# A change to a kernel

A Trainium2 kernel in Tile. Each change is traced through the code before it is run; then its result is given, and at the end why.

## The inputs

From the reference program:

~~~python
D_MODEL = 1024
BATCH = 1
SEQ = 256
DEPTH = 2
D_MIX = D_MODEL
CONV_DIM = D_MIX // 4
CONV_K = 3
MLA_HEADS = 8
MLA_NOPE = 64
MLA_ROPE = 32
MLA_V = 64
MLA_Q_RANK = 384
MLA_KV_RANK = 256
LRU_DIM = D_MIX // 4
LRU_BLOCKS = 4
LRU_BW = LRU_DIM // LRU_BLOCKS
LRU_CONV_K = 4
LRU_C = 8.0
ROPE_THETA = 10000.0
Q_BLOCK = 128
D_FF = 3584
N_EXPERTS = 8
TOP_K = 2
N_DENSE = (DEPTH + 1) // 2
N_MOE = DEPTH // 2
DN_ALPHA = (2.0 * DEPTH) ** 0.25
DN_BETA = (8.0 * DEPTH) ** -0.25
LN_EPS = 1e-5
RMS_EPS = 1e-6
IN_SPLITS = (CONV_DIM, CONV_DIM, CONV_DIM, MLA_Q_RANK, MLA_KV_RANK, MLA_ROPE, LRU_DIM, LRU_DIM)
D_IN = sum(IN_SPLITS)
MIX_SPLITS = (CONV_DIM, MLA_HEADS * MLA_V, LRU_DIM)
kernel_name = "hymba_style_conv_mla_rglru_moe_encoder"
~~~

The reference program's inputs, by name, type and shape:

~~~text
x: float32 [1, 256, 1024]
ln_in_g: float32 [1024]
ln_in_b: float32 [1024]
w_in: float32 [2, 1024, 1952]
conv_w: float32 [2, 3, 256]
q_norm_g: float32 [2, 384]
w_uq: float32 [2, 384, 768]
kv_norm_g: float32 [2, 256]
w_ukv: float32 [2, 256, 1024]
lru_conv_w: float32 [2, 4, 256]
lru_conv_b: float32 [2, 256]
lru_wa: float32 [2, 2, 4, 64, 64]
lru_ba: float32 [2, 2, 256]
lru_wi: float32 [2, 2, 4, 64, 64]
lru_bi: float32 [2, 2, 256]
lru_lam: float32 [2, 2, 256]
mix_norm_g: float32 [2, 1024]
w_out: float32 [2, 1024, 1024]
ln1_g: float32 [2, 1024]
ln1_b: float32 [2, 1024]
dense_w_gate: float32 [1, 1024, 3584]
dense_w_up: float32 [1, 1024, 3584]
dense_w_down: float32 [1, 3584, 1024]
moe_w_router: float32 [1, 1024, 8]
moe_w_gate: float32 [1, 8, 1024, 3584]
moe_w_up: float32 [1, 8, 1024, 3584]
moe_w_down: float32 [1, 8, 3584, 1024]
ln2_g: float32 [2, 1024]
ln2_b: float32 [2, 1024]
~~~

## The kernel

This version passes the check below. Parts that the changes do not touch are left out, as marked.

~~~python
from contextlib import ExitStack
import numpy as np
import concourse.bass as bass
import concourse.tile as tile
from concourse import mybir
from concourse._compat import with_exitstack
from concourse.masks import make_identity
F32 = mybir.dt.float32
F32R = mybir.dt.float32r
I32 = mybir.dt.int32
AF = mybir.ActivationFunctionType
OP = mybir.AluOpType
AX = mybir.AxisListType
P = 128
D = 1024
S = 256
NB = S // P
DC = D // P
HEADS = 8
EXPERTS = 8
FB = 7
ALPHA = 4.0 ** 0.25
LN_EPS = 1e-5
RMS_EPS = 1e-6
# ... lines 25 to 30 stand in the diff
RING = 8
PIECES = 4
class Pair:
    def __init__(self, hi, lo):
        self.hi, self.lo = hi, lo
    def __getitem__(self, key):
        return Pair(self.hi[key], self.lo[key] if self.lo is not None else None)
@with_exitstack
def hybrid_encoder_kernel(ctx, tc, x_in, pp_in, lnr_in, tab_in, wa_in, wm_in, out):
    nc = tc.nc
    V, A, G, T = nc.vector, nc.scalar, nc.gpsimd, nc.tensor
    consts = ctx.enter_context(tc.tile_pool(name="consts", bufs=1))
    ring = ctx.enter_context(tc.tile_pool(name="ring", bufs=RING))
    pieces = ctx.enter_context(tc.tile_pool(name="pieces", bufs=PIECES))
    state = ctx.enter_context(tc.tile_pool(name="state", bufs=1))
    small = ctx.enter_context(tc.tile_pool(name="small", bufs=4))
    psum = ctx.enter_context(tc.tile_pool(name="psum", bufs=8, space=bass.MemoryType.PSUM))
    def mm(dst, lhsT, rhs, start, stop):
        if isinstance(lhsT, Pair):
            terms = [(lhsT.hi, rhs.hi)]
            if rhs.lo is not None:
                terms.append((lhsT.hi, rhs.lo))
            if lhsT.lo is not None:
                terms.append((lhsT.lo, rhs.hi))
        else:
            terms = [(lhsT, rhs)]
        for i, (a, b) in enumerate(terms):
            T.matmul(dst, lhsT=a, rhs=b, start=start and i == 0,
                     stop=stop and i == len(terms) - 1, skip_group_check=True)
    def bank(name):
# ... lines 61 to 67 stand in the diff
            cursor[1] = ring.tile([P, TILE], F32, name="w", tag="w")
# ... lines 69 to 81 stand in the diff
        nc.sync.dma_start(out=t, in_=x_in[b * P:(b + 1) * P, :])
# ... lines 83 to 114 stand in the diff
        V.tensor_scalar_add(ve, mv[:, 1:2], LN_EPS)
# ... lines 116 to 122 stand in the diff
        banks = [bank("xTp") for _ in range(4)]
        for b in range(NB):
            for q in range(4):
                for k in range(2):
                    c = 2 * q + k
                    T.transpose(banks[q][:, k * S + b * P:k * S + (b + 1) * P],
                                xs[b][:, c * P:(c + 1) * P], ident)
        for q in range(4):
            dh = hi[:, 2 * q:2 * q + 2, :].rearrange("p c t -> p (c t)")
            dl = lo[:, 2 * q:2 * q + 2, :].rearrange("p c t -> p (c t)")
            A.copy(dh, banks[q])
            V.tensor_tensor(dl, banks[q], dh.bitcast(F32), op=OP.subtract)
        return Pair(hi, lo)
    cdec = consts.tile([P, 8], F32, name="cdec")
    hbias = consts.tile([P, 2, 8], F32, name="hbias")
    def decay_consts():
        lam = consts.tile([P, 8], F32, name="lam")
        for l in range(2):
            o = l * PP_L
            V.tensor_scalar_mul(hbias[:, l, :], pp[:, o + PP_BA:o + PP_BA + 8], 0.5)
            V.tensor_scalar_mul(lam[:, 4 * l:4 * l + 4], pp[:, o + PP_LAM:o + PP_LAM + 4], -1.0)
        na = consts.tile([P, 8], F32, name="nabs")
        V.tensor_scalar_mul(na, lam, -1.0)
        V.tensor_tensor(na, na, lam, op=OP.min)
        base = consts.tile([P, 1], F32, name="ebase")
        V.memset(base, float(np.e))
        t = consts.tile([P, 8], F32, name="texp")
        G.tensor_tensor(t, base.to_broadcast([P, 8]), na, op=OP.pow)
        s = consts.tile([P, 8], F32, name="sat")
        V.tensor_scalar_add(s, t, 2.0)
        V.reciprocal(s, s)
        V.tensor_tensor(s, s, t, op=OP.mult)
        z = consts.tile([P, 8], F32, name="zat")
        V.tensor_tensor(z, s, s, op=OP.mult)
        acc = consts.tile([P, 8], F32, name="accat")
        V.tensor_scalar_mul(acc, z, 1.0 / 17.0)
        for k in (15, 13, 11, 9, 7, 5, 3):
            V.scalar_tensor_tensor(acc, acc, 1.0 / k, z, op0=OP.add, op1=OP.mult)
        V.scalar_tensor_tensor(acc, acc, 1.0, s, op0=OP.add, op1=OP.mult)
        V.tensor_scalar(lam, lam, 0.0, 2.0, op0=OP.max, op1=OP.mult)
        V.scalar_tensor_tensor(cdec, acc, 4.0, lam, op0=OP.mult, op1=OP.add)
    def rms_scale(sqs, n, name):
        pb = bank("rms_" + name)
        for b in range(NB):
            for i, s in enumerate(sqs):
                T.matmul(pb[:, b * P:(b + 1) * P], lhsT=s[:, b * P:(b + 1) * P], rhs=ones,
                         start=b == 0 and i == 0, stop=i == len(sqs) - 1, skip_group_check=True)
        ve = small.tile([P, NB], F32, name="rve", tag="rve")
        V.tensor_scalar(ve, pb[:, 0:NB * P:P], 1.0 / n, RMS_EPS, op0=OP.mult, op1=OP.add)
        rstd = small.tile([P, NB], F32, name="rrs_" + name, tag="rrs_" + name, bufs=1)
        G.tensor_tensor(rstd, ve, mhalf.to_broadcast([P, NB]), op=OP.pow)
        return rstd
    def bcast_cols(rstd, name):
        pb = bank("bc_" + name)
        for b in range(NB):
            T.matmul(pb[:, b * P:(b + 1) * P], lhsT=rstd[:, b:b + 1].to_broadcast([P, P]), rhs=ident,
                     start=b == 0, stop=True, skip_group_check=True)
        return pb[:, 0:S]
    def mixer(l, xT):
        o = l * PP_L
        def col(i):
            return pp[:, o + i:o + i + 1]
        with tc.tile_pool(name=f"mix{l}", bufs=1) as mx:
            def tmp(name, shape=(P, 512), tag="t", bufs=10):
                return mx.tile(list(shape), F32, name=name, tag=tag, bufs=bufs)
# ... lines 188 to 195 stand in the diff
                pr = half(name)
                A.activation(pr.hi, src, AF.Copy, scale=g)
                V.scalar_tensor_tensor(pr.lo, src, g, pr.hi.bitcast(F32), op0=OP.mult, op1=OP.subtract)
                return pr
            def square(name, src):
# ... lines 201 to 227 stand in the diff
            xc = tmp("xc", tag="xc", bufs=1)
# ... lines 229 to 283 stand in the diff
                    for i in range(2):
                        g0 = ((d * 2 + kind) * 2 + i) * P
                        T.matmul(pg[:, i * S:(i + 1) * S], lhsT=wgate[:, g0:g0 + P], rhs=xc[:, i * S:(i + 1) * S],
                                 start=i == 0, stop=True, skip_group_check=True)
                    t = tmp(f"th{kind}")
                    for i in range(2):
                        A.activation(t[:, i * S:(i + 1) * S], pg[:, i * S:(i + 1) * S], AF.Tanh,
                                     scale=0.5, bias=hbias[:, l, kind * 4 + d * 2 + i:kind * 4 + d * 2 + i + 1])
                    th.append(t)
                s = th[0]
                for i in range(2):
                    c = cdec[:, 4 * l + 2 * d + i:4 * l + 2 * d + i + 1]
# ... lines 296 to 317 stand in the diff
                            V.tensor_tensor_scan(h[:, sl], r[:, sl], u[:, sl], 0.0, op0=OP.mult, op1=OP.add)
# ... lines 319 to 332 stand in the diff
                    V.scalar_tensor_tensor(yi, yi, col(PP_MG + m0 + i), rb, op0=OP.mult, op1=OP.mult)
                    pr = half("yn")
                    A.copy(pr.hi, yi)
# ... lines 336 to 342 stand in the diff
                    T.matmul(ps[:, b * S:(b + 1) * S], lhsT=qs[h][:, b * P:(b + 1) * P], rhs=kt[:, h, :],
# ... lines 344 to 359 stand in the diff
                for j in range(NB):
                    for b in range(NB):
                        T.transpose(pt[:, j * S + b * P:j * S + (b + 1) * P],
                                    pe[:, b * S + j * P:b * S + (j + 1) * P], ident)
                pT = tmp("pT", tag="pT", bufs=2)
                A.copy(pT, pt)
                pTs[h] = pT
            yms, msq, po = [], [], [None]
            def values(h):
                k = h % 2
                if k == 0:
                    po[0] = bank("po")
                pT = pTs.pop(h)
                for j in range(NB):
                    T.matmul(po[0][64 * k:64 * k + 64, 0:S], lhsT=vt[:, j, h * 64:(h + 1) * 64],
                             rhs=pT[:, j * S:(j + 1) * S], start=j == 0, stop=j == NB - 1,
                             skip_group_check=True)
# ... lines 377 to 461 stand in the diff
                    mm(acc[b][k], hs[n][:, b * P:(b + 1) * P], ds[n][:, k * 512:(k + 1) * 512], first, last)
# ... lines 463 to 474 stand in the diff
                hp = fp.tile([P, 2, S], F32R, name="hp", tag="hp", bufs=5)
# ... lines 476 to 492 stand in the diff
            G.iota(iota, pattern=[[1, P]], base=0, channel_multiplier=0, allow_small_or_imprecise_dtypes=True)
            tri = mp.tile([P, P], F32, name="tri", bufs=1)
            G.affine_select(tri, ones, pattern=[[1, P]], base=0, channel_multiplier=-1,
                            compare_op=OP.is_gt, fill=0.0)
            lowm = mp.tile([P, 8, 8], F32, name="lowm", bufs=1)
            G.affine_select(lowm, ones[:, 0:64].rearrange("p (a b) -> p a b", a=8), pattern=[[1, 8], [-1, 8]],
                            base=0, channel_multiplier=0, compare_op=OP.is_gt, fill=0.0)
            xh, xl = [], []
            for b in range(NB):
                h = mp.tile([P, D], F32R, name=f"xh{b}", bufs=1)
                A.copy(h, xs[b])
                lo = mp.tile([P, D], F32R, name=f"xl{b}", bufs=1)
                V.tensor_tensor(lo, xs[b], h.bitcast(F32), op=OP.subtract)
                xh.append(h)
                xl.append(lo)
# ... lines 508 to 511 left out
            V.tensor_tensor(rwl, rw, rwh.bitcast(F32), op=OP.subtract)
            rwp = Pair(rwh, rwl)
            plg = bank("plg")
            for c in range(DC):
                mm(plg[0:EXPERTS, 0:S], rwp[:, c * EXPERTS:(c + 1) * EXPERTS], xT[:, c, :], c == 0, c == DC - 1)
# ... lines 517 to 526 left out
            nm = mp.tile([P, NB], F32, name="rnm", bufs=1)
# ... lines 528 to 530 left out
            for b in range(NB):
# ... lines 532 to 546 left out
                sm = mp.tile([P, 1], F32, name="rsm")
# ... lines 548 to 577 left out
            def gather(pair, shift):
# ... lines 579 to 585 left out
                for q in range(4):
# ... lines 587 to 595 left out
                    pv = pb.rearrange("p (c e s) -> p c e s", c=2, e=2)
# ... lines 597 to 618 left out
            def scatter(ohT, gs, py):
                y = state.tile([P, 2, D], F32R, name="y", tag="xT_hi")
                for k in range(2):
                    sl = slice(k * 512, (k + 1) * 512)
# ... lines 623 to 625 left out
                for b in range(NB):
                    for k in range(2):
                        sl = slice(k * 512, (k + 1) * 512)
# ... lines 629 to 632 left out
            def experts(shift):
# ... lines 634 to 641 left out
                for e in range(EXPERTS):
                    xg = work[e][0]
                    for fb in range(FB):
                        pgu = []
                        hp = None
                        for i in range(2):
                            pb = bank("gu")
                            for q in range(4):
                                w = piece()
                                for k in range(2):
                                    c = 2 * q + k
                                    mm(pb, xg[:, c, :], w[:, k * 512:(k + 1) * 512], c == 0, c == DC - 1)
                            pgu.append(pb)
                            if i == 0 and last is not None:
                                hp = turn(last[0])
                        h = mp.tile([P, 512], F32, name="h", tag="h", bufs=2)
                        A.activation(h, pgu[0], AF.Silu)
                        V.tensor_tensor(h, h, pgu[1], op=OP.mult)
                        if last is not None:
                            finish(hp, *last[1:])
                        if fb == 3 and e % 2 == 1 and e + 1 < EXPERTS:
                            work[e + 1], work[e + 2] = gather((e + 1, e + 2), shift)
                        if fb == 0:
                            py = [bank(f"py{k}") for k in range(2)]
# ... lines 666 to 668 left out
            cnt = nc.values_load(flag[0:1, 0:1], min_val=0, max_val=S,
                                 skip_runtime_bounds_check_because="at most every token is counted")
            with tc.If(cnt > P):
                stream.extend((wm_in, i) for i in range(wm_in.shape[0]))
                experts(P)
            for b in range(NB):
# ... lines 675 to 692 stand in the diff
def _moe_order():
    order, late = [], []
    for e in range(EXPERTS):
        for b in range(FB):
            order += [(e, b, i, q) for i in range(2) for q in range(4)]
# ... lines 698 to 700 left out
def _pack(x, ln_in_g, ln_in_b, w_in, conv_w, q_norm_g, w_uq, kv_norm_g, w_ukv, lru_conv_w, lru_conv_b,
          lru_wa, lru_ba, lru_wi, lru_bi, lru_lam, mix_norm_g, w_out, ln1_g, ln1_b, dense_w_gate,
          dense_w_up, dense_w_down, moe_w_router, moe_w_gate, moe_w_up, moe_w_down, ln2_g, ln2_b):
    f = np.float32
    def cols(v):
        return np.asarray(v).reshape(-1, P).T
# ... lines 707 to 710 left out
    pp.append(np.asarray(moe_w_router)[0].reshape(DC, P, EXPERTS).transpose(1, 0, 2).reshape(P, -1))
    pp = np.concatenate(pp, axis=1)
    lnr = np.stack([ln_in_g, ln_in_b, ln1_g[0], ln1_b[0], ln2_g[0], ln2_b[0],
                    ln1_g[1], ln1_b[1], ln2_g[1], ln2_b[1]])
    pos = np.arange(S, dtype=f)
    inv = (f(10000.0) ** (-np.arange(0, 32, 2, dtype=f) / f(32))).astype(f)
    ang = (pos[:, None] * inv[None, :]).astype(f)
# ... lines 718 to 727 stand in the diff
        n = w.shape[1] // P
        return w.reshape(DC, P, n, P).transpose(2, 1, 0, 3).reshape(n, P, PIECE)
    def moving(w):
        return w.reshape(-1, P, D)
    def tiles(ps):
        a = np.stack(ps)
        return a.reshape(-1, 2, P, PIECE).transpose(0, 2, 1, 3).reshape(-1, P, TILE)
    def pad(a):
        return np.concatenate([a, np.zeros((P, PIECE - a.shape[1]), f)], axis=1)
    def mixer_pieces(l):
        w = np.asarray(w_in[l])
        kr = w[:, 1408:1440]
        z = np.concatenate([w[:, 768:1408], kr, swapped(kr), np.zeros((D, 64), f), w[:, 1696:1952],
                            w[:, 1440:1696], w[:, 0:768]], axis=1)
        z = stationary(z)
        uq = np.asarray(w_uq[l]).reshape(384, HEADS, 96)
        uq = np.concatenate([uq, swapped(uq[..., 64:96])], axis=-1)
        uq = uq.reshape(3, P, 4, 2, P).transpose(2, 1, 3, 0, 4).reshape(4, P, 768)
        ukv = np.asarray(w_ukv[l]).reshape(256, HEADS, 128)
        uk = ukv[..., 0:64].reshape(2, P, 4, P).transpose(1, 2, 0, 3).reshape(P, 1024)
        uv = ukv[..., 64:128].reshape(2, P, 512).transpose(1, 0, 2).reshape(P, 1024)
        gates = np.zeros((P, 2, 2, 2, P), f)
        for d in range(2):
            for k, src in enumerate((lru_wa, lru_wi)):
                for n in range(4):
# ... lines 753 to 760 stand in the diff
    ffn = []
    for n in range(FB * 4):
        ffn += [wg[n], wu[n]] + ([wd[n - 1]] if n else [])
    ffn.append(wd[-1])
    wa = tiles(mixer_pieces(0) + ffn + mixer_pieces(1))
    wm = np.empty((EXPERTS * FB * 12, P, PIECE), f)
    order = _moe_order()
    where = {k: i for i, k in enumerate(order)}
    for i, w in enumerate((moe_w_gate, moe_w_up)):
        w = np.asarray(w)[0].reshape(EXPERTS, 4, 2, P, FB, 512)
        for e in range(EXPERTS):
            for b in range(FB):
                for q in range(4):
                    wm[where[e, b, i, q]].reshape(P, 2, 512)[...] = w[e, q, :, :, b].transpose(1, 0, 2)
    w = np.asarray(moe_w_down)[0].reshape(EXPERTS, FB, 4, P, D)
    for e in range(EXPERTS):
        for b in range(FB):
            for q in range(4):
                wm[where[e, b, 2, q]] = w[e, b, q]
    wm = wm.reshape(-1, 2, P, PIECE).transpose(0, 2, 1, 3).reshape(-1, P, TILE)
    return {"x": np.asarray(x).reshape(S, D), "pp": pp, "lnr": lnr, "tab": tab, "wa": wa,
            "wm": wm}
def kernel(**inputs):
# ... lines 784 to 788 left out
    for name, a in _pack(**{k: np.asarray(v) for k, v in inputs.items()}).items():
        a = np.ascontiguousarray(a)
        arrays[f"in_{name}_dram"] = a
        args.append(nc.dram_tensor(f"in_{name}_dram", a.shape, mybir.dt.from_np(a.dtype), kind="ExternalInput").ap())
    args.append(nc.dram_tensor("out_0_dram", (1, S, D), F32, kind="ExternalOutput").ap()[0])
# ... lines 794 to 797 left out
~~~

## The check

Each version is built for the chip and then run in the instruction-level simulator with its race detector on. The run must end, and the outputs must be finite and agree with the reference within bounds. A version can fail by a data race, a semaphore race, a deadlock, NaN or inf, wrong values, a read of memory that it has not written, or a refusal by the build. The simulator fills memory that was never written with NaN and refuses most reads of bytes that still belong to an earlier tile. Tile gives a tile its slot at its first write; tiles of one tag take their slots in the order in which the code first writes them, while other ready work may be reordered; a deadlock over slots is found when the kernel is built. The race detector takes semaphore waits and drains, with what follows from them, as order. Queue order serves between TensorE's matmuls and transposes, except in the row-tile case below; on another engine it does not order a compute instruction's write after an earlier compute instruction's read, whatever the distance. It also counts as data races, when nothing orders them, two engines on one PSUM bank and 32-partition quadrant, reads included; two matmuls from different row tiles of one tiling mode into one bank and quadrant; and two Pool instructions in which different Q7 cores both read or both write the same 16 partitions, the cores being counted from each operand's start partition. A wait on an engine's compute instruction covers its earlier compute instructions. Most reads of SBUF or PSUM bytes last written under another tensor's name are refused, padding included.

## Change 1, to the kernel above

~~~diff
--- before.py
+++ after.py
@@ -25,6 +25,7 @@
 TILE = 2048
 PIECE = 1024
 PP_CONVW, PP_QG, PP_KVG, PP_LCW, PP_LCB = 0, 6, 9, 11, 19
+MIX_KINDS = [PIECE] * 4 + [0] + [PIECE] * 8 + [768] * 2 + [PIECE] * 2 + [768] + [PIECE] * 2 + [768] + [PIECE] * 10
 PP_BA, PP_BI, PP_LAM, PP_MG, PP_L = 21, 25, 29, 33, 41
 PP_ROUTER = 2 * PP_L
 PP_N = PP_ROUTER + DC * EXPERTS
@@ -61,7 +62,9 @@
         return psum.tile([P, 512], F32, name=name, tag="bank")
     stream = [(wa_in, i) for i in range(wa_in.shape[0])] + [(wm_in, i) for i in range(wm_in.shape[0])]
     cursor = [0, None]
-    def raw_piece():
+    ready = []
+    kinds = MIX_KINDS + [PIECE] * (12 * FB) + MIX_KINDS
+    def load_piece():
         i, k = divmod(cursor[0], TILE // PIECE)
         if k == 0:
             src, j = stream[i]
@@ -69,13 +72,26 @@
             nc.sync.dma_start(out=cursor[1], in_=src[j])
         cursor[0] += 1
         return cursor[1][:, k * PIECE:(k + 1) * PIECE]
-    def piece(n=PIECE):
-        src = raw_piece()[:, :n]
-        hi = pieces.tile([P, PIECE], F32R, name="hi", tag="hi")
-        lo = pieces.tile([P, PIECE], F32R, name="lo", tag="lo")
-        A.copy(hi[:, :n], src)
-        V.tensor_tensor(lo[:, :n], src, hi[:, :n].bitcast(F32), op=OP.subtract)
-        return Pair(hi, lo)
+    def ahead(n, lo_engine=None):
+        while len(ready) < n:
+            kind = kinds[cursor[0]] if cursor[0] < len(kinds) else PIECE
+            src = load_piece()
+            if kind == 0:
+                ready.append(src)
+                continue
+            hi = pieces.tile([P, PIECE], F32R, name="hi", tag="hi")
+            lo = pieces.tile([P, PIECE], F32R, name="lo", tag="lo")
+            A.copy(hi[:, :kind], src[:, :kind])
+            (lo_engine or V).tensor_tensor(lo[:, :kind], src[:, :kind], hi[:, :kind].bitcast(F32), op=OP.subtract)
+            ready.append(Pair(hi, lo))
+    def take(look=PIECES - 1):
+        if not ready:
+            ahead(1)
+        w = ready.pop(0)
+        ahead(look)
+        return w
+    def piece():
+        return take(0)
     xs = []
     for b in range(NB):
         t = state.tile([P, D], F32, name=f"x{b}")
@@ -83,32 +99,33 @@
         xs.append(t)
     lnp = ctx.enter_context(tc.tile_pool(name="lnp", bufs=1))
     rows = {}
-    def load_rows(i):
+    def load_rows(i, eng=nc.gpsimd):
         for j in range(2):
             t = lnp.tile([P, D], F32, name=f"lnrow{j}")
             src = lnr_in[2 * i + j:2 * i + j + 1, :]
-            nc.sync.dma_start(out=t, in_=src.to_broadcast([P, D]))
+            eng.dma_start(out=t, in_=src.to_broadcast([P, D]))
             rows[i, j] = t
-    load_rows(0)
+    load_rows(0, nc.sync)
     pp = consts.tile([P, PP_N], F32, name="pp")
     nc.sync.dma_start(out=pp, in_=pp_in)
-    tab = consts.tile([P, 512], F32, name="tab")
+    tab = consts.tile([P, 2 * S + P], F32, name="tab")
     ident = consts.tile([P, P], F32, name="ident")
     make_identity(nc, ident)
     ones = consts.tile([P, P], F32, name="ones")
     G.memset(ones, 1.0)
     mhalf = consts.tile([P, 1], F32, name="mhalf")
     G.memset(mhalf, -0.5)
-    fold = consts.tile([64, P], F32, name="fold")
-    G.memset(fold, 0.0)
-    for r in range(2):
-        for c in range(2):
-            V.tensor_copy(fold[32 * r:32 * r + 32, 64 + 32 * c:96 + 32 * c],
-                          ident[32 * r:32 * r + 32, 32 * r:32 * r + 32])
-    def layer_norm(b, r, i):
+    def layer_norm(b, r, i, adds=()):
         stats = small.tile([P, 2, 6], F32, name="stats", tag="stats")
         for h in range(2):
-            V.bn_stats(stats[:, h, :], r[:, h * 512:(h + 1) * 512])
+            sl = slice(h * 512, (h + 1) * 512)
+            for src, scale, k in adds:
+                if k == h:
+                    if scale is None:
+                        V.scalar_tensor_tensor(r[:, sl], r[:, sl], ALPHA, src, op0=OP.mult, op1=OP.add)
+                    else:
+                        V.scalar_tensor_tensor(r[:, sl], src, scale, r[:, sl], op0=OP.mult, op1=OP.add)
+            V.bn_stats(stats[:, h, :], r[:, sl])
         mv = small.tile([P, 2], F32, name="mv", tag="mv")
         V.bn_aggr(mv, stats)
         ve = small.tile([P, 1], F32, name="ve", tag="ve")
@@ -116,7 +133,9 @@
         rstd = small.tile([P, 1], F32, name="rstd", tag="rstd")
         G.tensor_tensor(rstd, ve, mhalf, op=OP.pow)
         V.scalar_tensor_tensor(r, r, mv[:, 0:1], rows[i, 0], op0=OP.subtract, op1=OP.mult)
-        V.scalar_tensor_tensor(xs[b], r, rstd, rows[i, 1], op0=OP.mult, op1=OP.add)
+        for h in range(2):
+            sl = slice(h * 512, (h + 1) * 512)
+            V.scalar_tensor_tensor(xs[b][:, sl], r[:, sl], rstd, rows[i, 1][:, sl], op0=OP.mult, op1=OP.add)
     def transpose_x():
         hi = state.tile([P, DC, S], F32R, name="xT_hi", tag="xT_hi")
         lo = state.tile([P, DC, S], F32R, name="xT_lo", tag="xT_lo")
@@ -188,8 +207,13 @@
             def half(name):
                 t = mx.tile([P, 2, S], F32R, name=name, tag="half", bufs=8)
                 return Pair(t[:, 0, :], t[:, 1, :])
+            later = []
+            def tick(n=1):
+                for _ in range(n):
+                    if later:
+                        later.pop(0)()
             def zgroup(dst, m=P, start=True):
-                w = piece(PIECE)
+                w = take()
                 for c in range(DC):
                     mm(dst, w[:, c * P:c * P + m], xT[:, c, :], start and c == 0, c == DC - 1)
             def scaled_pair(name, src, g):
@@ -201,27 +225,6 @@
                 s = tmp(name, (P, S), tag="sq", bufs=5)
                 A.activation(s, src, AF.Square)
                 return s
-            cq, qsq, ckv, kvsq = [], [], [], []
-            for i in range(3):
-                pz = bank("zq")
-                zgroup(pz[:, 0:S])
-                cq.append(scaled_pair(f"cq{i}", pz[:, 0:S], col(PP_QG + i)))
-                qsq.append(square(f"qsq{i}", pz[:, 0:S]))
-            for i in range(2):
-                pz = bank("zkv")
-                zgroup(pz[:, 0:S])
-                ckv.append(scaled_pair(f"ckv{i}", pz[:, 0:S], col(PP_KVG + i)))
-                kvsq.append(square(f"kvsq{i}", pz[:, 0:S]))
-                if i == 0:
-                    rq = rms_scale(qsq, 384, "q")
-            kt = mx.tile([P, HEADS, S], F32, name="kt")
-            pz = bank("zkr")
-            zgroup(pz[0:64, 0:S], m=64)
-            kr = tmp("kr", (64, S), tag="kr", bufs=1)
-            V.tensor_tensor(kr, pz[0:64, 0:S], tab[0:64, S:2 * S], op=OP.mult)
-            rkv = rms_scale(kvsq, 256, "kv")
-            tq = tmp("tq", (P, S), tag="tq", bufs=1)
-            V.tensor_tensor(tq, bcast_cols(rq, "q"), tab[:, 0:S], op=OP.mult)
             lxp = tmp("lxp", (P, 2, S + 3), tag="lxp", bufs=1)
             G.memset(lxp[:, :, 0:1], 0.0)
             G.memset(lxp[:, :, S + 1:S + 3], 0.0)
@@ -229,55 +232,28 @@
             pz = bank("zlx")
             for i in range(2):
                 zgroup(pz[:, i * S:(i + 1) * S], start=i == 0)
-                if i == 0:
-                    pk = bank("krot")
-                    T.matmul(pk[:, 0:S], lhsT=fold, rhs=kr, start=True, stop=True)
-                    krow = pk[64:128, None, 0:S].to_broadcast([64, 4, S])
-                    A.copy(kt[64:128, 0:4, :], krow)
-                    V.tensor_copy(kt[64:128, 4:8, :], krow)
-                    rkb = tmp("rkb", (P, S), tag="rkb", bufs=1)
-                    V.tensor_copy(rkb, bcast_cols(rkv, "kv"))
             A.copy(lxp[:, :, 1:S + 1], pz.rearrange("p (c t) -> p c t", c=2))
+            if l == 0:
+                decay_consts()
             for i in range(2):
                 d = xc[:, i * S:(i + 1) * S]
                 V.tensor_scalar(d, lxp[:, i, 0:S], col(PP_LCW + i), col(PP_LCB + i), op0=OP.mult, op1=OP.add)
                 for j in range(1, 4):
                     V.scalar_tensor_tensor(d, lxp[:, i, j:j + S], col(PP_LCW + 2 * j + i), d,
                                            op0=OP.mult, op1=OP.add)
-            w = piece()
-            for hp in range(4):
-                pk = bank("pk")
-                for c in range(2):
-                    mm(pk[:, 0:S], w[:, (hp * 2 + c) * P:(hp * 2 + c + 1) * P], ckv[c], c == 0, c == 1)
-                for k in range(2):
-                    V.tensor_tensor(kt[0:64, 2 * hp + k, :], pk[64 * k:64 * k + 64, 0:S],
-                                    rkb[64 * k:64 * k + 64, :], op=OP.mult)
-            vt = mx.tile([P, NB, 512], F32, name="vt")
-            w = piece()
-            for b in range(NB):
-                pv = bank("pv")
-                for c in range(2):
-                    mm(pv, ckv[c][:, b * P:(b + 1) * P], w[:, c * 512:(c + 1) * 512], c == 0, c == 1)
-                A.activation(vt[:, b, :], pv, AF.Copy, scale=rkv[:, b:b + 1])
-            wgate = raw_piece()
-            qs, uqw = {}, {}
-            def make_q(h):
-                if h >= HEADS:
-                    return
-                if h % 2 == 0:
-                    uqw[h // 2] = piece(768)
-                w = uqw[h // 2]
-                pq = bank("pq")
-                for c in range(3):
-                    k = (h % 2) * 3 + c
-                    mm(pq[:, 0:S], w[:, k * P:(k + 1) * P], cq[c], c == 0, c == 2)
-                q = tmp("q", (P, S), tag="q", bufs=3)
-                V.tensor_tensor(q, pq[:, 0:S], tq, op=OP.mult)
-                qs[h] = q
-            make_q(0)
-            make_q(1)
+            cq, qsq, ckv, kvsq = [], [], [], []
+            def zq(i):
+                pz = bank("zq")
+                zgroup(pz[:, 0:S])
+                cq.append(scaled_pair(f"cq{i}", pz[:, 0:S], col(PP_QG + i)))
+                qsq.append(square(f"qsq{i}", pz[:, 0:S]))
+            def zkv(i):
+                pz = bank("zkv")
+                zgroup(pz[:, 0:S])
+                ckv.append(scaled_pair(f"ckv{i}", pz[:, 0:S], col(PP_KVG + i)))
+                kvsq.append(square(f"kvsq{i}", pz[:, 0:S]))
             ss, us, rs = [], [], []
-            for d in range(2):
+            def gates(d, wgate):
                 th = []
                 for kind in range(2):
                     pg = bank("pg")
@@ -296,22 +272,23 @@
                     A.activation(s[:, i * S:(i + 1) * S], s[:, i * S:(i + 1) * S], AF.Tanh, scale=c, bias=c)
                 r = tmp("r")
                 G.tensor_scalar(r, s, 1.0, None, op0=OP.add)
+                G.tensor_scalar(s, s, 1e-30, None, op0=OP.max)
                 ss.append(s)
                 us.append(th[1])
                 rs.append(r)
-            def recurrence():
-                hs = []
-                for d in range(2):
-                    V.tensor_scalar_max(ss[d], ss[d], 1e-30)
-                    A.activation(ss[d], ss[d], AF.Sqrt)
-                for d in range(2):
+            hsum = []
+            def queue_recurrence():
+                def inv(d, i):
+                    sl = slice(i * S, (i + 1) * S)
+                    V.reciprocal(rs[d][:, sl], rs[d][:, sl])
+                def gate_input(d):
                     s, u, r = ss[d], us[d], rs[d]
-                    V.reciprocal(r, r)
+                    V.scalar_tensor_tensor(u, u, 1.0, xc, op0=OP.add, op1=OP.mult)
                     G.tensor_tensor(s, s, r, op=OP.mult)
-                    V.scalar_tensor_tensor(u, u, 1.0, xc, op0=OP.add, op1=OP.mult)
                     G.tensor_tensor(u, u, s, op=OP.mult)
                     G.tensor_scalar(r, r, 2.0, -1.0, op0=OP.mult, op1=OP.add)
-                    h = s
+                def scan(d):
+                    u, r, h = us[d], rs[d], ss[d]
                     for i in range(2):
                         sl = slice(i * S, (i + 1) * S)
                         if d == 0:
@@ -319,14 +296,124 @@
                         else:
                             V.tensor_tensor_scan(h[:, sl][:, ::-1], r[:, sl][:, ::-1], u[:, sl][:, ::-1], 0.0,
                                                  op0=OP.mult, op1=OP.add)
-                    hs.append(h)
-                G.tensor_tensor(hs[0], hs[0], hs[1], op=OP.add)
-                return hs[0]
-            def group_norm(y, m0, name):
+                def total():
+                    G.tensor_tensor(ss[0], ss[0], ss[1], op=OP.add)
+                    hsum.append(ss[0])
+                for d in range(2):
+                    for i in range(2):
+                        later.append(lambda d=d, i=i: inv(d, i))
+                    later.append(lambda d=d: gate_input(d))
+                later.append(lambda: None)
+                later.append(lambda: scan(0))
+                later.append(lambda: scan(1))
+                later.append(total)
+            zq(0)
+            zq(1)
+            wgate = take()
+            gates(0, wgate)
+            zq(2)
+            gates(1, wgate)
+            for d in range(2):
+                A.activation(ss[d], ss[d], AF.Sqrt)
+            queue_recurrence()
+            zkv(0)
+            tick()
+            rq = rms_scale(qsq, 384, "q")
+            zkv(1)
+            tick()
+            pz = bank("zkr")
+            zgroup(pz[0:64, 0:S], m=64)
+            kr = tmp("kr", (64, S), tag="kr", bufs=1)
+            V.tensor_tensor(kr, pz[0:64, 0:S], tab[0:64, S:2 * S], op=OP.mult)
+            tq = tmp("tq", (P, S), tag="tq", bufs=1)
+            V.tensor_tensor(tq, bcast_cols(rq, "q"), tab[:, 0:S], op=OP.mult)
+            rkv = rms_scale(kvsq, 256, "kv")
+            tick()
+            vt = mx.tile([P, NB, 512], F32, name="vt")
+            w = take()
+            for b in range(NB):
+                pv = bank("pv")
+                for c in range(2):
+                    mm(pv, ckv[c][:, b * P:(b + 1) * P], w[:, c * 512:(c + 1) * 512], c == 0, c == 1)
+                A.activation(vt[:, b, :], pv, AF.Copy, scale=rkv[:, b:b + 1])
+            rkb = tmp("rkb", (P, S), tag="rkb", bufs=1)
+            V.tensor_copy(rkb, bcast_cols(rkv, "kv"))
+            kt = mx.tile([P, HEADS, S], F32, name="kt")
+            pk = bank("krot")
+            T.matmul(pk[:, 0:S], lhsT=tab[0:64, 2 * S:2 * S + P], rhs=kr, start=True, stop=True)
+            krow = pk[64:128, None, 0:S].to_broadcast([64, 4, S])
+            A.copy(kt[64:128, 0:4, :], krow)
+            A.copy(kt[64:128, 4:8, :], krow)
+            tick()
+            w = take()
+            for hp in range(4):
+                pk = bank("pk")
+                for c in range(2):
+                    mm(pk[:, 0:S], w[:, (hp * 2 + c) * P:(hp * 2 + c + 1) * P], ckv[c], c == 0, c == 1)
+                for k in range(2):
+                    V.tensor_tensor(kt[0:64, 2 * hp + k, :], pk[64 * k:64 * k + 64, 0:S],
+                                    rkb[64 * k:64 * k + 64, :], op=OP.mult)
+            tick()
+            qs = {}
+            def make_q(h0):
+                w = take()
+                for h in (h0, h0 + 1):
+                    pq = bank("pq")
+                    for c in range(3):
+                        k = (h % 2) * 3 + c
+                        mm(pq[:, 0:S], w[:, k * P:(k + 1) * P], cq[c], c == 0, c == 2)
+                    q = tmp("q", (P, S), tag="q", bufs=4)
+                    V.tensor_tensor(q, pq[:, 0:S], tq, op=OP.mult)
+                    qs[h] = q
+            gl = {}
+            zb = [None]
+            def filler(i):
+                if i % 2 == 0:
+                    zb[0] = bank("zf")
+                pz = zb[0]
+                zgroup(pz[:, (i % 2) * S:(i % 2 + 1) * S], start=i % 2 == 0)
+                if i == 1:
+                    gl["cc"] = tmp("cc")
+                    A.copy(gl["cc"], pz)
+                elif i == 3:
+                    up = tmp("up", (P, 2, S + 2), tag="up", bufs=1)
+                    G.memset(up[:, :, 0:1], 0.0)
+                    G.memset(up[:, :, S + 1:S + 2], 0.0)
+                    V.tensor_tensor(up[:, :, 1:S + 1], pz.rearrange("p (c t) -> p c t", c=2),
+                                    gl["cc"].rearrange("p (c t) -> p c t", c=2), op=OP.mult)
+                    yc = gl["yc"] = tmp("yc")
+                    def taps(c):
+                        d = yc[:, c * S:(c + 1) * S]
+                        V.tensor_scalar(d, up[:, c, 0:S], col(PP_CONVW + c), None, op0=OP.mult)
+                        for j in range(1, 3):
+                            V.scalar_tensor_tensor(d, up[:, c, j:j + S], col(PP_CONVW + 2 * j + c), d,
+                                                   op0=OP.mult, op1=OP.add)
+                    later.append(lambda: taps(0))
+                    later.append(lambda: taps(1))
+                elif i == 5:
+                    gl["cb"] = tmp("cb")
+                    A.copy(gl["cb"], pz)
+                    G.tensor_tensor(gl["yc"], gl["yc"], gl["cb"], op=OP.mult)
+                    group_square("c", gl["yc"])
+                elif i == 7:
+                    gx2 = tmp("gx2")
+                    A.activation(gx2, pz, AF.Square)
+                    gh = tmp("gh")
+                    A.activation(gh, pz, AF.Copy, scale=0.5)
+                    G.tensor_scalar(gx2, gx2, 0.044715, 1.0, op0=OP.mult, op1=OP.add)
+                    V.tensor_tensor(gx2, pz, gx2, op=OP.mult)
+                    A.activation(gx2, gx2, AF.Tanh, scale=float(np.sqrt(2.0 / np.pi)))
+                    V.scalar_tensor_tensor(gh, gx2, 1.0, gh, op0=OP.add, op1=OP.mult)
+                    G.tensor_tensor(gh, gh, hsum[0], op=OP.mult)
+                    gl["yl"] = gh
+                    group_square("l", gh)
+            gsq = {}
+            def group_square(name, y):
                 sq = tmp("ysq")
                 A.activation(sq, y, AF.Square)
-                rs = rms_scale([sq[:, 0:S], sq[:, S:2 * S]], 256, name)
-                rb = bcast_cols(rs, name)
+                gsq[name] = [sq[:, 0:S], sq[:, S:2 * S]]
+            def group_norm(name, y, rstd, m0):
+                rb = bcast_cols(rstd, name)
                 prs = []
                 for i in range(2):
                     yi = y[:, i * S:(i + 1) * S]
@@ -336,7 +423,7 @@
                     G.tensor_tensor(pr.lo, yi, pr.hi.bitcast(F32), op=OP.subtract)
                     prs.append(pr)
                 return prs
-            probs, pTs = {}, {}
+            probs, pTs, sums = {}, {}, {}
             def scores(h):
                 ps = bank("ps")
                 for b in range(NB):
@@ -344,16 +431,20 @@
                              start=b == 0, stop=True, skip_group_check=True)
                 nm = small.tile([P, NB], F32, name="nm", tag="nm")
                 V.tensor_reduce(nm, ps.rearrange("p (b k) -> p b k", b=NB), axis=AX.X, op=OP.max, negate=True)
+                return ps, nm
+            def softmax(h, ps, nm):
                 pe = tmp("pe", tag="pe", bufs=2)
                 sm = small.tile([P, NB], F32, name="sm", tag="sm")
                 for b in range(NB):
                     A.activation(pe[:, b * S:(b + 1) * S], ps[:, b * S:(b + 1) * S], AF.Exp,
                                  bias=nm[:, b:b + 1], accum_out=sm[:, b:b + 1])
+                probs[h], sums[h] = pe, sm
+            def normalise(h):
+                pe, sm = probs[h], sums[h]
                 V.reciprocal(sm, sm)
                 for b in range(NB):
                     V.tensor_scalar(pe[:, b * S:(b + 1) * S], pe[:, b * S:(b + 1) * S], sm[:, b:b + 1], None,
                                     op0=OP.mult)
-                probs[h] = pe
             def flip(h):
                 pe = probs.pop(h)
                 pt = bank("pt")
@@ -377,85 +468,68 @@
                 if k == 1:
                     yms.append(scaled_pair("ym", po[0][:, 0:S], col(PP_MG + 2 + h // 2)))
                     msq.append(square("msq", po[0][:, 0:S]))
-            gl = {}
-            zb = [None]
-            def filler(i):
-                if i % 2 == 0:
-                    zb[0] = bank("zf")
-                pz = zb[0]
-                zgroup(pz[:, (i % 2) * S:(i % 2 + 1) * S], start=i % 2 == 0)
-                if i == 1:
-                    gx2 = tmp("gx2")
-                    A.activation(gx2, pz, AF.Square)
-                    gh = tmp("gh")
-                    A.activation(gh, pz, AF.Copy, scale=0.5)
-                    G.tensor_scalar(gx2, gx2, 0.044715, 1.0, op0=OP.mult, op1=OP.add)
-                    V.tensor_tensor(gx2, pz, gx2, op=OP.mult)
-                    A.activation(gx2, gx2, AF.Tanh, scale=float(np.sqrt(2.0 / np.pi)))
-                    V.scalar_tensor_tensor(gh, gx2, 1.0, gh, op0=OP.add, op1=OP.mult)
-                    gl["g"] = gh
-                elif i == 3:
-                    gl["cb"] = tmp("cb")
-                    A.copy(gl["cb"], pz)
-                elif i == 5:
-                    gl["cc"] = tmp("cc")
-                    A.copy(gl["cc"], pz)
-                elif i == 7:
-                    up = tmp("up", (P, 2, S + 2), tag="up", bufs=1)
-                    G.memset(up[:, :, 0:1], 0.0)
-                    G.memset(up[:, :, S + 1:S + 2], 0.0)
-                    V.tensor_tensor(up[:, :, 1:S + 1], pz.rearrange("p (c t) -> p c t", c=2),
-                                    gl["cc"].rearrange("p (c t) -> p c t", c=2), op=OP.mult)
-                    yc = tmp("yc")
-                    for c in range(2):
-                        d = yc[:, c * S:(c + 1) * S]
-                        V.tensor_scalar(d, up[:, c, 0:S], col(PP_CONVW + c), None, op0=OP.mult)
-                        for j in range(1, 3):
-                            V.scalar_tensor_tensor(d, up[:, c, j:j + S], col(PP_CONVW + 2 * j + c), d,
-                                                   op0=OP.mult, op1=OP.add)
-                    G.tensor_tensor(yc, yc, gl["cb"], op=OP.mult)
-                    gl["yc"] = yc
-            for i in range(HEADS + 1):
-                if i < HEADS:
-                    scores(i)
-                if i > 0:
-                    flip(i - 1)
-                make_q(i + 2)
-                if i < HEADS:
-                    filler(i)
-                if i > 0:
-                    values(i - 1)
-                if i == 0:
-                    h = recurrence()
-                if i == 2:
-                    G.tensor_tensor(gl["g"], gl["g"], h, op=OP.mult)
-                if i == 6:
-                    yl = group_norm(gl["g"], 6, "l")
-            yc = group_norm(gl["yc"], 0, "c")
-            rm = rms_scale(msq, 512, "m")
-            acc = [[bank(f"acc{b}{h}") for h in range(2)] for b in range(NB)]
-            for i, pr in enumerate(yc + yl):
-                w = piece()
+            filler(0)
+            tick()
+            filler(1)
+            tick()
+            make_q(0)
+            tick()
+            acc = None
+            def project(i, pr):
+                w = take()
                 for b in range(NB):
                     for h in range(2):
                         mm(acc[b][h], pr[:, b * P:(b + 1) * P], w[:, h * 512:(h + 1) * 512], i == 0, i == 3)
+            load_rows(1 + 2 * l)
+            ync = ynl = None
+            for i in range(HEADS + 1):
+                if i < HEADS:
+                    ps, nm = scores(i)
+                if i > 0:
+                    flip(i - 1)
+                if i < HEADS:
+                    softmax(i, ps, nm)
+                if i in (0, 2, 4):
+                    make_q(i + 2)
+                if i == 4:
+                    rc = rms_scale(gsq["c"], 256, "c")
+                if i == 5:
+                    ync = group_norm("c", gl["yc"], rc, 0)
+                if i < 6:
+                    filler(i + 2)
+                elif i < 8:
+                    if i == 6:
+                        acc = [[bank(f"acc{b}{h}") for h in range(2)] for b in range(NB)]
+                    project(i - 6, ync[i - 6])
+                if i < HEADS:
+                    normalise(i)
+                if i == 7:
+                    rl = rms_scale(gsq["l"], 256, "l")
+                tick()
+                if i > 0:
+                    values(i - 1)
+            ynl = group_norm("l", gl["yl"], rl, 6)
+            rm = rms_scale(msq, 512, "m")
+            for i in range(2):
+                project(2 + i, ynl[i])
             for b in range(NB):
                 for h in range(2):
                     sl = slice(h * 512, (h + 1) * 512)
                     V.scalar_tensor_tensor(xs[b][:, sl], xs[b][:, sl], ALPHA, acc[b][h], op0=OP.mult, op1=OP.add)
-            ws = [piece() for _ in range(4)]
+            ws = [take(0) for _ in range(4)]
             for b in range(NB):
+                sts = []
                 for h in range(2):
                     pa = bank(f"accm{b}{h}")
                     for i in range(4):
                         mm(pa, yms[i][:, b * P:(b + 1) * P], ws[i][:, h * 512:(h + 1) * 512], i == 0, i == 3)
-                    sl = slice(h * 512, (h + 1) * 512)
-                    V.scalar_tensor_tensor(xs[b][:, sl], pa, rm[:, b:b + 1], xs[b][:, sl], op0=OP.mult, op1=OP.add)
-                layer_norm(b, xs[b], 1 + 2 * l)
+                    sts.append((pa, rm[:, b:b + 1], h))
+                layer_norm(b, xs[b], 1 + 2 * l, sts)
     def dense(xT):
         with tc.tile_pool(name="ffn", bufs=2) as fp:
             acc = [[bank(f"dacc{b}{h}") for h in range(2)] for b in range(NB)]
             hs, ds = {}, {}
+            load_rows(2)
             def down(n, b):
                 first, last = n == 0, n == FB * 4 - 1
                 for k in range(2):
@@ -463,12 +537,10 @@
             for n in range(FB * 4):
                 pgu = bank("gu")
                 for k in range(2):
-                    w = piece()
+                    w = take()
                     for c in range(DC):
                         mm(pgu[:, k * S:(k + 1) * S], w[:, c * P:(c + 1) * P], xT[:, c, :],
                            k == 0 and c == 0, c == DC - 1)
-                if n > 0:
-                    ds[n - 1] = piece()
                 h = fp.tile([P, S], F32, name="h", tag="h", bufs=3)
                 A.activation(h, pgu[:, 0:S], AF.Silu)
                 V.tensor_tensor(h, h, pgu[:, S:2 * S], op=OP.mult)
@@ -476,17 +548,16 @@
                 A.copy(hp[:, 0, :], h)
                 G.tensor_tensor(hp[:, 1, :], h, hp[:, 0, :].bitcast(F32), op=OP.subtract)
                 hs[n] = Pair(hp[:, 0, :], hp[:, 1, :])
+                if n > 0:
+                    ds[n - 1] = take(PIECES - 1 if n < FB * 4 - 1 else 1)
                 if n > 0 and n < FB * 4 - 1:
                     for b in range(NB):
                         down(n - 1, b)
-            ds[FB * 4 - 1] = piece()
+            ds[FB * 4 - 1] = take(0)
             for b in range(NB):
                 for n in range(FB * 4 - 2, FB * 4):
                     down(n, b)
-                for h in range(2):
-                    sl = slice(h * 512, (h + 1) * 512)
-                    V.scalar_tensor_tensor(xs[b][:, sl], xs[b][:, sl], ALPHA, acc[b][h], op0=OP.mult, op1=OP.add)
-                layer_norm(b, xs[b], 2)
+                layer_norm(b, xs[b], 2, [(acc[b][h], None, h) for h in range(2)])
     def moe(xT):
         with tc.tile_pool(name="moe", bufs=2) as mp:
             iota = mp.tile([P, P], F32, name="iota", bufs=1)
@@ -675,18 +746,18 @@
                 layer_norm(b, xs[b], 4)
                 nc.sync.dma_start(out=out[b * P:(b + 1) * P, :], in_=xs[b])
     nc.sync.dma_start(out=tab, in_=tab_in)
-    decay_consts()
-    for b in range(NB):
-        layer_norm(b, xs[b], 0)
-    xT = transpose_x()
-    load_rows(1)
-    mixer(0, xT)
-    xT = transpose_x()
-    load_rows(2)
-    dense(xT)
-    xT = transpose_x()
-    load_rows(3)
-    mixer(1, xT)
+    with tc.manual_schedule():
+        for b in range(NB):
+            layer_norm(b, xs[b], 0)
+        ahead(PIECES - 1, G)
+        xT = transpose_x()
+        mixer(0, xT)
+        ahead(PIECES - 1, G)
+        xT = transpose_x()
+        dense(xT)
+        ahead(PIECES - 1, G)
+        xT = transpose_x()
+        mixer(1, xT)
     xT = transpose_x()
     load_rows(4)
     moe(xT)
@@ -718,10 +789,13 @@
     cos, sin = np.cos(ang).T, np.sin(ang).T
     rope = np.concatenate([cos, cos, -sin, sin]).astype(f)
     scale = f(96 ** -0.5)
-    tab = np.zeros((P, 2 * S), f)
+    tab = np.zeros((P, 2 * S + P), f)
     tab[0:64, 0:S] = scale
     tab[64:128, 0:S] = rope * scale
-    tab[0:64, S:] = rope
+    tab[0:64, S:2 * S] = rope
+    for r in range(64):
+        tab[r, 2 * S + 64 + r % 32] = 1.0
+        tab[r, 2 * S + 96 + r % 32] = 1.0
     def swapped(a):
         return np.concatenate([a[..., 16:32], a[..., 0:16]], axis=-1)
     def stationary(w):
@@ -753,8 +827,8 @@
                     r = 64 * (n % 2)
                     gates[r:r + 64, d, k, n // 2, r:r + 64] = src[l][d][n]
         wo = moving(np.asarray(w_out[l]))
-        return [z[0], z[1], z[2], z[3], z[4], z[5], z[6], z[7], uk, uv, gates.reshape(P, 1024), pad(uq[0]),
-                pad(uq[1]), z[8], z[9], pad(uq[2]), z[10], z[11], pad(uq[3]), z[12], z[13], z[14], z[15],
+        return [z[6], z[7], z[0], z[1], gates.reshape(P, 1024), z[2], z[3], z[4], z[5], uv, uk, z[12], z[13],
+                pad(uq[0]), pad(uq[1]), z[14], z[15], pad(uq[2]), z[10], z[11], pad(uq[3]), z[8], z[9],
                 wo[0], wo[1], wo[6], wo[7], wo[2], wo[3], wo[4], wo[5]]
     wg, wu = stationary(np.asarray(dense_w_gate)[0]), stationary(np.asarray(dense_w_up)[0])
     wd = moving(np.asarray(dense_w_down)[0])
~~~

### Trace

1. The diff, in order.
 - `MIX_KINDS`: widths of the 31 mixer pieces, 0 marking the raw gate piece.
 - `load_piece`, `ahead`, `take`: lookahead over tags `w` (8 slots) and `hi`/`lo` (4 slots).
 - `load_rows`: selectable DMA queue. `tab` widens to 640 columns and `fold` goes away.
 - `layer_norm`: optional `adds`, and a last write in halves.
 - Mixer: a `later` queue with `tick`, `zq`/`zkv` closures, `gates`, a queued recurrence, `make_q` for two heads, fillers in a new order, and separate `scores`, `softmax` and `normalise`. `acc` banks open at i = 6, with `project`.
 - Dense: `take`, `load_rows(2)`, and sums moved into `layer_norm`.
 - Tail: `tc.manual_schedule()` and `ahead(PIECES - 1, G)`.
 - Host: the `tab` fold columns and a new piece order.

2. Do `MIX_KINDS` and the host list agree? Kinds: 4+1+8+2+2+1+2+1+10 = 31. Host: z6, z7, z0, z1 (4); gates (1); z2 to z5, uv, uk, z12, z13 (8); uq0, uq1 (2); z14, z15 (2); uq2; z10, z11 (2); uq3; z8, z9 and eight `wo` (10) = 31. The 0 and the four 768s land on gates and the `pad(uq)` pieces. Dense adds 28·3 = 84 = `12 * FB`. The total of 146 is even, so `wm` starts on a fresh tile.

3. Is each piece consumed as what it is? `lxp` takes z6, z7. Then come `zq(0)`, `zq(1)`, `wgate`, `zq(2)`, `zkv(0)`, `zkv(1)` and `zkr` (z5), then uv for `vt` and uk for `pk`. `filler(0)`, `filler(1)` take z12, z13 and `make_q(0)` takes uq0. In the loop: uq1, z14 (i=0); z15 (1); uq2, z10 (2); z11 (3); uq3, z8 (4); z9 (5); wo0 (6); wo1 (7). Afterwards wo6, wo7, then wo2 to wo5. The old fillers took z8/z9 for gelu, z10/z11 for `cb`, z12/z13 for `cc` and z14/z15 for the product. The new branches i = 1, 3, 5, 7 use `cc`, product, `cb`, gelu in matching order.

4. Can four `hi`/`lo` slots deadlock? `take()` holds one piece plus three ready ones, and the piece before has had its matmuls issued. At `ws`, three pieces are ready after wo7; the fourth `take(0)` calls `ahead(1)`, and wo7's readers precede it. At dense n = 27, `take(1)` leaves ds[26], wd[27] and one mixer piece, so three slots. This closes.

5. Can PSUM banks run out? At i = 7 the live set is at most four `acc`, `ps`, `pt`, `rms_l` and `po`, which is eight, and `ps`/`pt` readers are issued before `po`. At i = 6 the `zf` bank is finished. No shortage shows.

6. `q` has four slots. `make_q(4)` at i = 2 needs the slots of q0 and q1, both read by `scores(0)` and `scores(1)`. `make_q(6)` at i = 4 reuses q2 and q3, read at i = 2 and 3. This closes.

7. Fold in `tab`: rows 0 to 63 set columns 64 + r%32 and 96 + r%32 of the block at 2S. The old `fold` put a 32×32 identity at columns 64 and 96 for both row groups, giving the same matrix. Both matmul operands, `tab[0:64, ...]` and `kr`, start at partition 0. The DMA into `tab` comes before the mixer.

8. `gates` clamps with `G.tensor_scalar(s, s, 1e-30, ...)` in SBUF, so Pool touches no PSUM. `gate_input` and `total` likewise keep Pool on SBUF tiles. `ahead(..., G)` subtracts `src` and `hi`, both SBUF.

9. Does the `later` queue run each closure before its result is read? `queue_recurrence` appends, for d = 0 and 1, two `inv` and one `gate_input`: six entries. Then `later.append(lambda: None)` makes seven, `scan(0)` eight, `scan(1)` nine, `total` ten. Each `tick()` pops one entry, since `n=1`.

10. Ticks before the head loop: after `zkv(0)` (1), after `zkv(1)` (2), after `rkv` (3), after the `krot` copies (4), after the `pk` loop (5), after `filler(0)` (6), after `filler(1)` (7), after `make_q(0)` (8). The eighth runs `scan(0)`, leaving `scan(1)` and `total`.

11. Head loop. Each trip up to i = 5 calls `filler(i + 2)` before its own `tick()`.
 - i = 0: `filler(2)`, then the tick runs `scan(1)`.
 - i = 1: `filler(3)` makes `up` and `yc` and appends `taps(0)`, `taps(1)` behind `total`; the tick runs `total`, which fills `hsum`.
 - i = 2: `filler(4)`; the tick runs `taps(0)`, writing `yc[:, 0:256]`.
 - i = 3: `filler(5)` runs `G.tensor_tensor(gl["yc"], gl["yc"], gl["cb"], op=OP.mult)`, then `group_square("c", gl["yc"])`. Only afterwards does the tick run `taps(1)`.

12. Does anything else write `yc[:, 256:512]` before that multiply? `yc = gl["yc"] = tmp("yc")` is a fresh tile of tag `t`, with no memset. The only writers are `taps(0)` (columns 0 to 255) and `taps(1)` (256 to 511). The calls themselves are made in Python order, so the multiply is traced ahead of `taps(1)`; no dependency can make it wait for a write traced later. The Pool multiply therefore reads 256 columns that this tile never wrote.

13. What do those bytes hold? Tag `t` has ten slots. The mixer's earlier ones are `th0`, `th1`, `r` for each d (six), then `cc`; `yc` is the eighth. Its upper half is unwritten memory, or bytes of an earlier tile if a slot is reused. Both are faulty reads.

14. `hsum[0]` is appended at i = 1 and read in `filler(7)` at i = 5, so that queue result arrives in time. `gsq["c"]` exists before `rms_scale` at i = 4, though built from the bad half.

15. Dense and `layer_norm`: `adds` pairs each bank with its half `k`, and both halves of `r` are updated before `bn_aggr`. No earlier fault shows there.

16. Weighing: the certain fault is the read of `yc[:, 256:512]` in `filler(5)`, one tick before `taps(1)`, in layer 0 on every schedule. NaN or wrong values would only follow from that read. The forecast is a refused read of memory never written.

Verdict before the run: it reads memory that it has not written, or goes out of bounds (chance of passing: 4 in 100).

### Result

The version read memory that it had not written, or went out of bounds.

~~~text
RuntimeError: Attempt to read data for sbuf tensor yc_847 (id: 124) accessed memory that's partially uninitialized
~~~

## Trying a fix

Steps 11 and 12 found this: `yc_847` is the `yc` tile whose upper half `taps(1)` has not written when `filler(5)` multiplies it. The empty `later` entry costs the one tick missing. Dropping that spacer moves both taps ahead of `filler(5)` and keeps the queue.

~~~diff
--- before.py
+++ after.py
@@ -304,5 +304,4 @@
                         later.append(lambda d=d, i=i: inv(d, i))
                     later.append(lambda d=d: gate_input(d))
-                later.append(lambda: None)
                 later.append(lambda: scan(0))
                 later.append(lambda: scan(1))
~~~

Nine queued entries meet eight ticks before the head loop, so `total` runs at i = 0, `taps(0)` at i = 1 and `taps(1)` at i = 2, before `filler(5)` at i = 3. Both layers share this count. Slots of tag `t` are released no later, and `yc`, written one tick sooner, is only the eighth tile in ten slots, so no new shortage is expected. The remaining risk is a second fault that the stopped run hid, in the projections, dense block or expert tail. Chance of passing: 88 in 100.

The patched version passed the check.

The run bears out the forecast: with the spacer gone the check passes, though the patched version was not run on a chip. The patch cures the fault by putting `taps(1)` ahead of the multiply; `taps(0)` already stood ahead of it in change 1, so only one of the two taps had to cross. It gives up only the empty tick between `gate_input(1)` and `scan(0)`. The order still rests on counting ticks, so another entry in `later` would need a recount. No second fault showed behind the first.

## Why change 1 failed

Tracing follows the code's Python order, so the multiply in `filler(5)` cannot depend on a write that a later `tick()` traces. In the older kernel both halves of `yc` were written inline, just before the multiply.

A chip would be harmed (not run): the squares use stale data, and `taps(1)` then overwrites the product, leaving that half without `cb`.

The trace in hindsight. The verdict before the run was right, by the true cause. Steps 9 to 12 decided it, and their counts hold: ten entries, and eight ticks before the head loop. Step 13 left open whether the bytes were unwritten or an earlier tile's; eight tiles in ten slots need no reuse within the tag in layer 0, and the message calls the memory partially uninitialized. Step 14's remark on `gsq["c"]` is the same fault, which the patched version does not have.

To carry over. When inline work becomes closures in a shared queue drained one per tick, count the entries already waiting and the ticks up to each reader, and confirm every writer is popped before the reader's line is traced.
